# Earlier start of the expert-value stage, run inside the tail of the hidden-block loop, with the residual accumulator at a new SBUF offset

A Trainium2 kernel in raw Bass, reviewed for correctness before it was run.

## The reference

~~~python
import math
import jax, jax.numpy as jnp
from jax import lax
import numpy as np
D_MODEL = 1024
BATCH = 1
SEQ = 1024
DEPTH = 1
DEC_BATCH = 8
DEC_SEQ = 8
PAST_LEN = 2048
PAGE_SIZE = 128
MIX_A = 512
A_GROUPS = 4
A_GW = MIX_A // A_GROUPS
CHUNK = 128
N_HEADS = 8
N_KV = 2
HEAD_DIM = 64
GQA = N_HEADS // N_KV
MIX_B = N_HEADS * HEAD_DIM
WINDOW = 128
IN_COLS = 2 * MIX_A + (N_HEADS + 2 * N_KV) * HEAD_DIM
REL_BUCKETS = 32
REL_MAX_EXACT = REL_BUCKETS // 2
REL_MAX_DIST = 128
N_MEM = 256
MEM_HEADS = 4
MEM_HEAD_DIM = 128
MEM_INNER = MEM_HEADS * MEM_HEAD_DIM
PEER_HEADS = 8
PEER_KEYS = 128
PEER_N = PEER_KEYS * PEER_KEYS
PEER_HALF = 128
PEER_QDIM = 2 * PEER_HALF
PEER_TOPK = 16
PEER_BLOCK = 128
EPS = 1e-6
kernel_name = 'hymba_gmlp_swa_peer_step'
def rms_norm(x, g):
    xf = x.astype(jnp.float32)
    y = xf * lax.rsqrt(jnp.mean(xf * xf, axis=-1, keepdims=True) + EPS)
    return (y * g.astype(jnp.float32)).astype(x.dtype)
def layer_norm_groups(v, g, b):
    vf = v.astype(jnp.float32).reshape(v.shape[:-1] + (A_GROUPS, A_GW))
    mu = jnp.mean(vf, axis=-1, keepdims=True)
    var = jnp.mean(jnp.square(vf - mu), axis=-1, keepdims=True)
    y = (vf - mu) * lax.rsqrt(var + EPS)
    y = y * g.astype(jnp.float32).reshape(A_GROUPS, A_GW) + b.astype(jnp.float32).reshape(A_GROUPS, A_GW)
    return y.astype(v.dtype)
def t5_bucket(d):
    n = jnp.maximum(d, 0)
    nf = jnp.maximum(n, 1).astype(jnp.float32)
    large = REL_MAX_EXACT + (jnp.log(nf / REL_MAX_EXACT) / math.log(REL_MAX_DIST / REL_MAX_EXACT)
                             * (REL_BUCKETS - REL_MAX_EXACT)).astype(jnp.int32)
    large = jnp.minimum(large, REL_BUCKETS - 1)
    return jnp.where(n < REL_MAX_EXACT, n, large)
def rel_bias_logits(d, rel_bias):
    b = rel_bias[t5_bucket(d)]
    return jnp.moveaxis(b, -1, 0).reshape((N_KV, GQA) + d.shape).astype(jnp.float32)
def attend_sink(q, k, v, bias, mask, sink):
    s = jnp.einsum('...qkgd,...skd->...kgqs', q, k).astype(jnp.float32) / math.sqrt(HEAD_DIM) + bias
    s = jnp.where(mask, s, -1e30)
    sk = sink.astype(jnp.float32).reshape(N_KV, GQA, 1, 1)
    m = jnp.maximum(jnp.max(s, axis=-1, keepdims=True), sk)
    p = jnp.exp(s - m)
    p = p / (jnp.sum(p, axis=-1, keepdims=True) + jnp.exp(sk - m))
    return jnp.einsum('...kgqs,...skd->...qkgd', p.astype(v.dtype), v)
def mix_inputs(x, norm_g, w_in, ln_g, ln_b):
    xn = rms_norm(x, norm_g)
    h = xn @ w_in
    z = jax.nn.gelu(h[..., :2 * MIX_A])
    u = z[..., :MIX_A]
    v = layer_norm_groups(z[..., MIX_A:], ln_g, ln_b)
    r = h[..., 2 * MIX_A:]
    lead = x.shape[:-1]
    q = r[..., :MIX_B]
    k = r[..., MIX_B:MIX_B + N_KV * HEAD_DIM].reshape(lead + (N_KV, HEAD_DIM))
    vb = r[..., MIX_B + N_KV * HEAD_DIM:].reshape(lead + (N_KV, HEAD_DIM))
    return u, v, q, k, vb
def spatial_gate_prompt(v, w_s, b_s):
    B, S = v.shape[:2]
    vc = v.reshape(B, S // CHUNK, CHUNK, A_GROUPS, A_GW)
    wm = w_s * jnp.tril(jnp.ones((CHUNK, CHUNK), w_s.dtype))
    out = jnp.einsum('gts,bcsgd->bctgd', wm, vc) + b_s.T[None, None, :, :, None]
    return out.reshape(B, S, A_GROUPS, A_GW)
def spatial_gate_sample(v, w_s, b_s):
    L = v.shape[1]
    wm = (w_s * jnp.tril(jnp.ones((CHUNK, CHUNK), w_s.dtype)))[:, :L, :L]
    return jnp.einsum('gts,bsgd->btgd', wm, v) + b_s[:, :L].T[None, :, :, None]
def swa_prompt(q, k, v, rel_bias, sink):
    B, S = q.shape[:2]
    nb = S // WINDOW
    qb = q.reshape(B, nb, WINDOW, N_KV, GQA, HEAD_DIM)
    kb = k.reshape(B, nb, WINDOW, N_KV, HEAD_DIM)
    vb = v.reshape(B, nb, WINDOW, N_KV, HEAD_DIM)
    padw = ((0, 0), (1, 0), (0, 0), (0, 0), (0, 0))
    kk = jnp.concatenate([jnp.pad(kb[:, :-1], padw), kb], axis=2)
    vv = jnp.concatenate([jnp.pad(vb[:, :-1], padw), vb], axis=2)
    qi = jnp.arange(WINDOW)[:, None] + WINDOW
    kj = jnp.arange(2 * WINDOW)[None, :]
    d = qi - kj
    band = (d >= 0) & (d < WINDOW)
    mask = band[None] & ((jnp.arange(nb)[:, None, None] > 0) | (kj[None] >= WINDOW))
    o = attend_sink(qb, kk, vv, rel_bias_logits(d, rel_bias), mask[None, :, None, None], sink)
    return o.reshape(B, S, MIX_B)
def swa_sample(q, k_new, v_new, k_buf, v_buf, rel_bias, sink):
    N, L = q.shape[:2]
    wb = k_buf.shape[1]
    kk = jnp.concatenate([k_buf, k_new], axis=1)
    vv = jnp.concatenate([v_buf, v_new], axis=1)
    d = (wb + jnp.arange(L))[:, None] - jnp.arange(wb + L)[None, :]
    mask = (d >= 0) & (d < WINDOW)
    qh = q.reshape(N, L, N_KV, GQA, HEAD_DIM)
    o = attend_sink(qh, kk, vv, rel_bias_logits(d, rel_bias), mask, sink)
    return o.reshape(N, L, MIX_B), kk[:, -wb:], vv[:, -wb:]
def mix_outputs(x, u, s, o_b, g_a, g_b, w_out):
    y_a = u * s.reshape(u.shape)
    y = jnp.concatenate([rms_norm(y_a, g_a), rms_norm(o_b, g_b)], axis=-1) @ w_out
    return x + y
def memory_kv(mem, g_src, w_mk, w_mv):
    N, M = mem.shape[:2]
    mn = rms_norm(mem, g_src)
    mk = (mn @ w_mk).reshape(N, M, MEM_HEADS, MEM_HEAD_DIM)
    mv = (mn @ w_mv).reshape(N, M, MEM_HEADS, MEM_HEAD_DIM)
    return mk, mv
def memory_attn(x, g, w_mq, w_mo, mk, mv):
    N, L = x.shape[:2]
    q = (rms_norm(x, g) @ w_mq).reshape(N, L, MEM_HEADS, MEM_HEAD_DIM)
    s = jnp.einsum('nlhd,nmhd->nhlm', q, mk).astype(jnp.float32) / math.sqrt(MEM_HEAD_DIM)
    p = jax.nn.softmax(s, axis=-1).astype(mv.dtype)
    o = jnp.einsum('nhlm,nmhd->nlhd', p, mv).reshape(N, L, MEM_INNER)
    return x + o @ w_mo
def peer_ffn(x, g, w_q, keys, e_u, e_v):
    N, L, D = x.shape
    xn = rms_norm(x, g).reshape(N * L, D)
    T = N * L
    nblk = -(-T // PEER_BLOCK)
    xb = jnp.pad(xn, ((0, nblk * PEER_BLOCK - T), (0, 0))).reshape(nblk, PEER_BLOCK, D)
    def one_block(xt):
        q = (xt @ w_q).reshape(PEER_BLOCK, PEER_HEADS, 2, PEER_HALF)
        s = jnp.einsum('thpc,hpnc->thpn', q, keys).astype(jnp.float32)
        s1, i1 = lax.top_k(s[:, :, 0], PEER_TOPK)
        s2, i2 = lax.top_k(s[:, :, 1], PEER_TOPK)
        cand = (s1[..., :, None] + s2[..., None, :]).reshape(PEER_BLOCK, PEER_HEADS, PEER_TOPK * PEER_TOPK)
        cidx = (i1[..., :, None] * PEER_KEYS + i2[..., None, :]).reshape(PEER_BLOCK, PEER_HEADS, PEER_TOPK * PEER_TOPK)
        sc, pos = lax.top_k(cand, PEER_TOPK)
        eidx = jnp.take_along_axis(cidx, pos, axis=-1)
        gate = jax.nn.softmax(sc, axis=-1)
        act = jax.nn.gelu(jnp.einsum('thkd,td->thk', e_u[eidx], xt).astype(jnp.float32))
        w = (gate * act).astype(xt.dtype)
        return jnp.einsum('thk,thkd->td', w, e_v[eidx])
    out = lax.map(one_block, xb).reshape(nblk * PEER_BLOCK, D)[:T].reshape(N, L, D)
    return x + out
def setup_inputs(seed: int = 0) -> dict:
    key = jax.random.key(seed)
    ks = jax.random.split(key, 32)
    f32 = jnp.float32
    def nrm(k, shape, scale):
        return jax.random.normal(k, shape, f32) * scale
    def gain(k, shape):
        return 1.0 + 0.01 * jax.random.normal(k, shape, f32)
    w_buf = min(WINDOW, PAST_LEN)
    D = D_MODEL
    return {
        'x_prompt': nrm(ks[0], (BATCH, SEQ, D), 1.0),
        'x_sample': nrm(ks[1], (DEC_BATCH, DEC_SEQ, D), 1.0),
        'mem_prompt': nrm(ks[2], (BATCH, N_MEM, D), 1.0),
        'cache_swa_k': nrm(ks[3], (DEPTH, DEC_BATCH, w_buf, N_KV, HEAD_DIM), 1.0),
        'cache_swa_v': nrm(ks[4], (DEPTH, DEC_BATCH, w_buf, N_KV, HEAD_DIM), 1.0),
        'cache_mem_k': nrm(ks[5], (DEPTH, DEC_BATCH, N_MEM, MEM_HEADS, MEM_HEAD_DIM), 1.0),
        'cache_mem_v': nrm(ks[6], (DEPTH, DEC_BATCH, N_MEM, MEM_HEADS, MEM_HEAD_DIM), 1.0),
        'norm_mix_g': gain(ks[7], (DEPTH, D)),
        'w_in': nrm(ks[8], (DEPTH, D, IN_COLS), D ** -0.5),
        'ln_v_g': gain(ks[9], (DEPTH, MIX_A)),
        'ln_v_b': nrm(ks[10], (DEPTH, MIX_A), 0.01),
        'spatial_w': nrm(ks[11], (DEPTH, A_GROUPS, CHUNK, CHUNK), CHUNK ** -0.5),
        'spatial_b': gain(ks[12], (DEPTH, A_GROUPS, CHUNK)),
        'attn_sinks': nrm(ks[13], (DEPTH, N_HEADS), 0.5),
        'rel_bias': nrm(ks[14], (REL_BUCKETS, N_HEADS), 0.5),
        'norm_a_out_g': gain(ks[15], (DEPTH, MIX_A)),
        'norm_b_out_g': gain(ks[16], (DEPTH, MIX_B)),
        'w_out': nrm(ks[17], (DEPTH, MIX_A + MIX_B, D), (MIX_A + MIX_B) ** -0.5),
        'norm_mem_g': gain(ks[18], (DEPTH, D)),
        'norm_memsrc_g': gain(ks[19], (DEPTH, D)),
        'w_mq': nrm(ks[20], (DEPTH, D, MEM_INNER), D ** -0.5),
        'w_mk': nrm(ks[21], (DEPTH, D, MEM_INNER), D ** -0.5),
        'w_mv': nrm(ks[22], (DEPTH, D, MEM_INNER), D ** -0.5),
        'w_mo': nrm(ks[23], (DEPTH, MEM_INNER, D), MEM_INNER ** -0.5),
        'norm_ffn_g': gain(ks[24], (DEPTH, D)),
        'peer_wq': nrm(ks[25], (DEPTH, D, PEER_HEADS * PEER_QDIM), D ** -0.5),
        'peer_keys': nrm(ks[26], (DEPTH, PEER_HEADS, 2, PEER_KEYS, PEER_HALF), PEER_HALF ** -0.5),
        'peer_u': nrm(ks[27], (DEPTH, PEER_N, D), D ** -0.5),
        'peer_v': nrm(ks[28], (DEPTH, PEER_N, D), PEER_HEADS ** -0.5),
        'norm_final_g': gain(ks[29], (D,)),
    }
def reference(x_prompt, x_sample, mem_prompt, cache_swa_k, cache_swa_v, cache_mem_k, cache_mem_v,
              norm_mix_g, w_in, ln_v_g, ln_v_b, spatial_w, spatial_b, attn_sinks, rel_bias,
              norm_a_out_g, norm_b_out_g, w_out, norm_mem_g, norm_memsrc_g, w_mq, w_mk, w_mv, w_mo,
              norm_ffn_g, peer_wq, peer_keys, peer_u, peer_v, norm_final_g):
    hp, hs = x_prompt, x_sample
    swa_k_p, swa_v_p, mem_k_p, mem_v_p = [], [], [], []
    swa_k_s, swa_v_s, chunk_v_s = [], [], []
    for l in range(DEPTH):
        u, v, q, k, vb = mix_inputs(hp, norm_mix_g[l], w_in[l], ln_v_g[l], ln_v_b[l])
        s_gate = spatial_gate_prompt(v, spatial_w[l], spatial_b[l])
        o_b = swa_prompt(q, k, vb, rel_bias, attn_sinks[l])
        hp = mix_outputs(hp, u, s_gate, o_b, norm_a_out_g[l], norm_b_out_g[l], w_out[l])
        swa_k_p.append(k[:, -WINDOW:])
        swa_v_p.append(vb[:, -WINDOW:])
        mk, mv = memory_kv(mem_prompt, norm_memsrc_g[l], w_mk[l], w_mv[l])
        mem_k_p.append(mk)
        mem_v_p.append(mv)
        hp = memory_attn(hp, norm_mem_g[l], w_mq[l], w_mo[l], mk, mv)
        hp = peer_ffn(hp, norm_ffn_g[l], peer_wq[l], peer_keys[l], peer_u[l], peer_v[l])
        u, v, q, k, vb = mix_inputs(hs, norm_mix_g[l], w_in[l], ln_v_g[l], ln_v_b[l])
        s_gate = spatial_gate_sample(v, spatial_w[l], spatial_b[l])
        o_b, kbuf, vbuf = swa_sample(q, k, vb, cache_swa_k[l], cache_swa_v[l], rel_bias, attn_sinks[l])
        hs = mix_outputs(hs, u, s_gate, o_b, norm_a_out_g[l], norm_b_out_g[l], w_out[l])
        swa_k_s.append(kbuf)
        swa_v_s.append(vbuf)
        chunk_v_s.append(v)
        hs = memory_attn(hs, norm_mem_g[l], w_mq[l], w_mo[l], cache_mem_k[l], cache_mem_v[l])
        hs = peer_ffn(hs, norm_ffn_g[l], peer_wq[l], peer_keys[l], peer_u[l], peer_v[l])
    y_prompt = rms_norm(hp, norm_final_g)
    y_sample = rms_norm(hs, norm_final_g)
    return (y_prompt, y_sample, jnp.stack(swa_k_p), jnp.stack(swa_v_p), jnp.stack(mem_k_p), jnp.stack(mem_v_p),
            jnp.stack(swa_k_s), jnp.stack(swa_v_s), jnp.stack(chunk_v_s))
_drawn_inputs = setup_inputs
def setup_inputs(seed=0):
    import zlib
    import numpy as np
    out = dict(_drawn_inputs(seed))
    spreads = {}
    factors = {'norm_mix_g': 3.422,
     'ln_v_g': 16.742,
     'ln_v_b': 14.809,
     'spatial_b': 5.39,
     'attn_sinks': 8.0,
     'norm_a_out_g': 4.485,
     'norm_b_out_g': 5.056,
     'norm_mem_g': 8.0,
     'norm_memsrc_g': 5.642,
     'norm_ffn_g': 23.897,
     'norm_final_g': 34.319}
    for name, (base, spread) in spreads.items():
        noise = np.random.default_rng([zlib.crc32(name.encode()), seed]).standard_normal(out[name].shape)
        drawn = base * np.exp(spread * noise) if base else spread * noise
        out[name] = __import__('jax').numpy.asarray(drawn.astype(out[name].dtype))
    for name, factor in factors.items():
        out[name] = (out[name] * factor).astype(out[name].dtype)
    return out
~~~

## The kernel before

This version passed the check below.

Parts that the change does not touch are left out, as marked.

~~~python
import numpy as np
import concourse.bass as bass
from concourse import mybir
from concourse.alu_op_type import AluOpType as ALU
F32 = mybir.dt.float32
F32R = mybir.dt.float32r
U32 = mybir.dt.uint32
ACT = mybir.ActivationFunctionType
AX = mybir.AxisListType
D = 1024
DC = D // 128
SEQ, DEC_B, DEC_L = 1024, 8, 8
SAMPLE = DEC_B * DEC_L
T = SEQ + SAMPLE
NT = SEQ // 128
GRP = 4
NH, NKV, HD = 8, 2, 64
MIXC = 512
KV = NKV * HD
IN_COLS = 2 * MIXC + NH * HD + 2 * KV
Q0, K0 = 2 * MIXC, 2 * MIXC + NH * HD
WIN = 128
SKEYS = WIN + DEC_L
NMEM, MH, MD = 256, 4, 128
MW = MH * MD
PH, PK, TOPK = 8, 128, 16
HK = PH * TOPK
NEG = -1e30
GONE = -3.0e38
EPS = 1e-6
BUCKETS = 32
TOEP = 384
TG = [(0, 364), (364, 364), (728, 360)]
NG = len(TG)
NQB = 2 * PH
NB = NQB + PK
SELECT0 = NQB + 2
PICK = 5
PICKED = SELECT0 + PICK * (NT + 1)
GATE0 = PICKED + 2
QUADS = T // 4
GATE1 = GATE0 + QUADS // 4
HALF = 16
QUAD = 4
TURN = NB - QUAD
NQUAD = PK // QUAD
OGRP = 2 * (NT + 1)
O_BANKS = 6
C_ID, C_FLIP, C_TRIL, C_BD, C_IOTA, C_OH, C_MASK, C_ROW = 0, 128, 256, 384, 448, 576, 960, 1344
C_W = C_ROW + SAMPLE
def width(t):
    return SAMPLE if isinstance(t, int) and t == NT else 128
def hymba_step_kernel(nc, x, mem, kTc, vc, mkTc, mvc, swa_k_old, swa_v_old, gains, rows, final, w_in, w_out,
                      wsT, wsS, sbias, sbiasS, rel, sinks, w_mq, w_mk, w_mv, w_mo, wq, keysT, u_t, v_w,
                      consts, y, swa_kp, swa_vp, mem_k, mem_v, swa_ks, swa_vs, chunk_v):
    toep_d = nc.dram_tensor("toeplitz_rows", [NH, TOEP], F32).ap()
    x3_d = nc.dram_tensor("x_before_peer", [T, D], F32).ap()
    hid_d = nc.dram_tensor("hidden_after_gelu", [PK, 128, T], F32).ap()
    gates_d = nc.dram_tensor("gates", [QUADS // HALF, 128, PK, 4 * HALF], F32).ap()
    base0 = nc.sbuf_base
    end = nc.sbuf_usable_end
    cursor = [base0]
    def sb(name, shape, dt=F32):
        size = int(np.prod(shape[1:])) * 4
        at = (cursor[0] + 31) // 32 * 32
        cursor[0] = at + size
        assert cursor[0] <= end, (name, cursor[0] - end)
        return nc.alloc_sbuf_tensor_at(name, shape, dt, offset=at)
    cst = sb("cst", [128, C_W])
    gain = sb("gain", [128, 6, DC])
    half = sb("half", [128, 8])
    ssq = sb("ssq", [128, 16])
    rst = sb("rst", [128, 16])
    var = sb("var", [128, 16])
    zero8 = sb("zero8", [128, 8])
    ident = cst[:, C_ID:C_ID + 128]
    common = cursor[0]
    xres = sb("xres", [128, NT + 1, D])
    xn = sb("xn", [128, D])
    xT = sb("xT", [128, DC, 128])
    sq = sb("sq", [128, D])
    sink = sb("sink", [128, NH])
    ab = cursor[0]
    win = sb("win", [128, DC, IN_COLS])
    wout = sb("wout", [128, DC, D])
    bias = sb("bias", [128, NH, 2 * WIN])
    kv = sb("kv", [128, NT + 1, 2 * KV])
    kTa = sb("kTa", [128, 2 * WIN])
    ktile = sb("ktile", [128, KV])
    z = sb("z", [128, 2 * MIXC])
    qT = sb("qT", [128, 4, 128])
    sc = sb("sc", [128, NH, 2 * WIN])
    PT = sb("PT", [128, NH, 2, 128])
    yA = sb("yA", [128, 2 * MIXC])
    yT = sb("yT", [128, DC, 128])
    vln = sb("vln", [128, MIXC])
    lnrow = sb("lnrow", [128, 2, MIXC])
    wsTs = sb("wsTs", [128, GRP, 128])
    wsSs = sb("wsSs", [SAMPLE, GRP, SAMPLE])
    sbs = sb("sbs", [128, GRP])
    sbsS = sb("sbsS", [SAMPLE, GRP])
    bnst = sb("bnst", [128, GRP, 6])
    bnag = sb("bnag", [128, GRP, 2])
    lnr = sb("lnr", [128, GRP])
    mx = sb("mx", [128, 4, NH])
    den = sb("den", [128, 2, NH])
    relS = sb("relS", [BUCKETS, NH])
    toepS = PT[0:NH, :, :, :].rearrange("p a b c -> p (a b c)")[:, 0:TOEP]
    hank = sc
    kTc_s = sb("kTc_s", [128, DEC_B, WIN])
    cursor[0] = ab
    vc_s = sb("vc_s", [128, DEC_B, KV])
    vnew = sb("vnew", [DEC_L, DEC_B, KV])
# ... lines 114 to 118 left out
    oTs = sb("oTs", [HD, 512])
    next_w = cursor[0]
    assert next_w + 2 * DC * MW * 4 <= ab + DC * IN_COLS * 4
    cursor[0] = ab
    mkT = sb("mkT", [128, MH, NMEM])
    mkv = sb("mkv", [128, 2, 2, MW])
    qTm = sb("qTm", [128, MH, 128])
    PTb = sb("PTb", [128, MH, 2, 128])
    Pm = sb("Pm", [128, MH, NMEM])
    mxb = sb("mxb", [128, 4, MH])
    assert cursor[0] <= next_w
    cursor[0] = next_w
    wmk = sb("wmk", [128, DC, MW])
    wmv = sb("wmv", [128, DC, MW])
    mkTc_s = sb("mkTc_s", [128, DEC_B, MH, NMEM])
    mvc_s = sb("mvc_s", [128, DEC_B, 2, MW])
    wmq = sb("wmq", [128, DC, MW])
    wmo = sb("wmo", [128, MH, D])
    oTb = sb("oTb", [128, MH, 128])
    xf = wmk[:, 0:2, :].rearrange("p a (b t) -> p (a b) t", t=128)
    xnc = wmk[:, 2:4, :].rearrange("p a b -> p (a b)")
    cursor[0] = common
    gs = sb("gs", [128, 2, PK, 4 * HALF])
    oneA = sb("oneA", [128, 2, 4, 128], F32R)
    plain = sb("plain", [128, 2, 4, 128])
    oneB = sb("oneB", [128, 2, 4, 2, 128], F32R)
    after_g = cursor[0]
    cursor[0] = common
    skey = sb("skey", [128, NT + 2, 2 * PH, PK])
    assert cursor[0] <= after_g
    cursor[0] = after_g
    xh = sb("xh", [128, DC, T], F32R)
    xl = sb("xl", [128, DC, T], F32R)
    after_x = cursor[0]
    ur = sb("ur", [128, 2, D])
    uh = sb("uh", [128, 2, D], F32R)
    ul = sb("ul", [128, 2, D], F32R)
    hid = sb("hid", [128, 2, T])
    at_sel = cursor[0]
    kys = sb("kys", [128, 2 * PH, PK])
    cursor[0] = at_sel
    selT = sb("selT", [128, 3, T])
    at_v16 = cursor[0]
    v16 = sb("v16", [128, 2 * PH, TOPK])
    i16 = sb("i16", [128, 2 * PH, TOPK], U32)
    top = sb("top", [128, PH, TOPK])
    pos = sb("pos", [128, PH, TOPK], U32)
    prow = sb("prow", [128, 2, HK], U32)
    i16f = sb("i16f", [128, PH, TOPK])
    sel = sb("sel", [128, 2, 3, HK])
    gsum = sb("gsum", [128, 2, PH])
    after_small = cursor[0]
    cursor[0] = at_v16
    gh = sb("gh", [128, T], F32R)
    assert cursor[0] <= after_small
    cursor[0] = common
    vr = sb("vr", [128, 2, D])
    act_in = sb("act_in", [128, 2, T])
    gate_in = sb("gate_in", [128, 2, T])
    vh0 = sb("vh0", [128, QUAD, D], F32R)
    vl0 = sb("vl0", [128, QUAD, D], F32R)
    w0a = sb("w0a", [128, 2, 2 * T], F32R)
    fgain = sb("fgain", [128, D])
    stack = sb("stack", [128, SAMPLE])
    assert cursor[0] <= after_g
    cursor[0] = after_g
    vh1 = sb("vh1", [128, QUAD, D], F32R)
    vl1 = sb("vl1", [128, QUAD, D], F32R)
    w1 = sb("w1", [128, QUAD, 2 * T], F32R)
    assert cursor[0] <= after_x
    acc = sb("acc", [128, NT + 1, D])
    w0b = sb("w0b", [128, 2, 2 * T], F32R)
    vh, vl = (vh0, vh1), (vl0, vl1)
    def wboth(par, j):
        return w1[:, j, :] if par else (w0a, w0b)[j // 2][:, j % 2, :]
    O_ORDER = [NT] + list(range(NT))
    Y_ORDER = [0, 1, 2, 3, NT, 4, 5, 6, 7]
    def slot(t):
        return (t + 1) % (NT + 1)
    cursor[0] = common
    yo = sb("yo", [128, 2, D])
    ysq = sb("ysq", [128, D])
    ps = nc.alloc_psum_tensor("ps", [128, 8, 512], F32)
    def banks(a, n):
        return ps[:, a:a + n, :].rearrange("p a b -> p (a b)")
    sems = {}
    def sem(name):
        if name not in sems:
            sems[name] = nc.alloc_semaphore(name)
        return sems[name]
    def need(e, name, value):
        if not (isinstance(value, int) and value <= 0):
            e.wait_ge(sem(name), value)
    class Chain:
        def __init__(self, e, name):
            self.e, self.name, self.base, self.k, self.off = e, name, 0, 0, 0
        def __call__(self, ins):
            self.mark(ins)
            self.wait()
        def mark(self, ins):
            ins.then_inc(sem(self.name), 1)
            self.k += 1
        def wait(self):
            self.e.wait_ge(sem(self.name), self.off + (self.base + self.k))
        def enter(self, i, start, per):
            self.base += self.k - start * per
            self.k = 0
            self.off, self.per = i * per, per
        def leave(self, end):
            assert self.k == self.per, (self.name, self.k, self.per)
            self.base += end * self.per
            self.k, self.off = 0, 0
    class Drained:
        def __init__(self, e):
            self.e = e
        def __call__(self, ins):
            self.e.drain()
        def mark(self, ins):
            pass
        def wait(self):
            self.e.drain()
    SEEN = []
    def seen(e, name):
        e.sem_inc(sem(name), 1)
        if name not in SEEN:
            SEEN.append(name)
    def wide(ap, n):
        return ap.unsqueeze(len(ap.shape)).to_broadcast([*ap.shape, n])
    CONSTS_IN = 16 * 3
    def known(t, v):
        return isinstance(t, int) and t == v
    LAST = NT
    def pe_transposes(src, dst, p, done):
        for dc in range(DC):
            i = nc.tensor.transpose(dst[:, dc * 128:dc * 128 + p], src[0:p, dc * 128:(dc + 1) * 128],
                                    ident[0:p, 0:p])
        i.then_inc(sem(done), 1)
# ... lines 256 to 735 left out
    ORD = [0, NT] + list(range(1, NT))
# ... lines 737 to 1016 left out
    def h_pe(e):
# ... lines 1018 to 1039 left out
        gating(NT, 4)
        for g in range(GATE1, NB):
            hidden_block(e, g, g)
    def split_high(e, g):
# ... lines 1044 to 1046 left out
    def quad_gates(n, part):
        return ps[:, 4 + 2 * (n % 2):6 + 2 * (n % 2), :].rearrange("p b (t s j) -> p s j (b t)", t=2, s=2)[:, part, :, :]
    def kept(n):
        s = n % HALF * 4
        return gs[:, n // HALF % 2, :, s:s + 4]
    def gates_high(e, n):
        hf = n // HALF
        e.wait_ge(sem("c_g"), n + 1)
        if n % HALF == 0 and hf >= 2:
            e.wait_ge(sem(f"gates_out_{hf % 2}"), hf // 2 * 16)
        nc.scalar.activation(kept(n), quad_gates(n, 0), ACT.Copy).then_inc(sem("c_ghi"), 1)
    def operand_high(e, n):
        e.wait_ge(sem("c_plain"), n + 1)
        need(e, "c_g", n - 1)
        for k in range(4):
            tok = slice(4 * n + k, 4 * n + k + 1)
            i = nc.scalar.activation(oneB[:, n % 2, k, 0, :], plain[:, n % 2, k, :], ACT.Copy, scale=gh[:, tok].bitcast(F32))
        i.then_inc(sem("c_high"), 1)
    def picks_kept(e, t):
        p = width(t)
        e.wait_ge(sem("c_selt"), t + 1)
        nc.scalar.activation(selT[:, :, cols(t)], ps[:, 6, 0:384].rearrange("p (a b) -> p a b", a=3)[:, :, 0:p],
                             ACT.Copy).then_inc(sem("c_selT"), 1)
        e.wait_ge(sem("c_selT"), t + 1)
        e.sem_inc(sem("c_selT_turn"), 1)
    def operand_next(e, n):
        if n + 2 < QUADS:
            operand_high(e, n + 2)
    def gates_out(e, hf):
        e.wait_ge(sem("c_free"), (hf + 1) * HALF)
        e.dma_start(gates_d[hf], gs[:, hf % 2, :, :]).then_inc(sem(f"gates_out_{hf % 2}"), 16)
    def h_act(e):
        e.sem_inc(sem("c_selT_turn"), 1)
        for g in range(NB):
            for k, (o, w) in enumerate(TG):
                e.wait_ge(sem("hidden"), g * NG + k + 1)
                if k == 0 and g >= 2:
                    if g - 2 < NQB:
                        e.wait_ge(sem("keys_mm"), (g - 1) * 3)
                    else:
                        e.wait_ge(sem(f"hid_out_{g % 2}"), (g - NQB) // 2 * 16)
                if GATE0 <= g < GATE1:
                    gates_high(e, (g - GATE0) * 4 + k)
                    operand_next(e, (g - GATE0) * 4 + k)
                nc.scalar.activation(hid[:, g % 2, o:o + w], ps[:, h_bank(g, k), 0:w],
                                     ACT.Copy if g < NQB else ACT.Gelu_apprx_tanh).then_inc(sem("gelu"), 1)
                if k == 0 and GATE0 + 4 <= g <= GATE1 and (g - GATE0) % 4 == 0:
                    gates_out(e, (g - GATE0) // 4 - 1)
            if g + 2 < NB:
                split_high(e, g + 2)
            if GATE0 <= g < GATE1:
                gates_high(e, (g - GATE0) * 4 + 3)
                operand_next(e, (g - GATE0) * 4 + 3)
            t, j = divmod(g - SELECT0, PICK)
            if 0 <= t <= NT and j == 3:
                p = width(t)
                e.wait_ge(sem("c_cen"), t + 1)
                nc.scalar.activation(sel[0:p, t % 2, 2, :], sel[0:p, t % 2, 2, :], ACT.Exp).then_inc(sem("c_exp"), 1)
            if 1 <= t <= NT and j == PICK - 1:
                picks_kept(e, t - 1)
            if g == PICKED:
                picks_kept(e, NT)
                nc.scalar.activation(gh[:], selT[:, 2, :], ACT.Copy).then_inc(sem("gh_ready"), 1)
            if g == PICKED + 1:
                operand_high(e, 0)
                operand_high(e, 1)
            if g > TURN:
                expert_high(e, g - TURN - 1)
    def split_low(e, g):
        e.wait_ge(sem("u_hi"), g + 1)
        nc.gpsimd.tensor_tensor(ul[:, g % 2, :], ur[:, g % 2, :], uh[:, g % 2, :].bitcast(F32), ALU.subtract).then_inc(sem("u_lo"), 1)
    def h_pool(e):
        for g in range(2, NB):
            split_low(e, g)
    def top16(ch, out16, idx16, vals, cnt):
        for k in range(cnt):
            nc.vector.max(out16[:, k, 0:8], vals[:, k, :])
        ch.wait()
        for k in range(cnt):
            nc.vector.max_index(idx16[:, k, 0:8], out16[:, k, 0:8], vals[:, k, :])
        ch.wait()
        for k in range(cnt):
            nc.vector.match_replace(out=vals[:, k, :], in_to_replace=out16[:, k, 0:8], in_values=vals[:, k, :], imm_value=GONE)
        ch.wait()
        for k in range(cnt):
            nc.vector.max(out16[:, k, 8:16], vals[:, k, :])
        ch.wait()
        for k in range(cnt):
            nc.vector.max_index(idx16[:, k, 8:16], out16[:, k, 8:16], vals[:, k, :])
        ch.wait()
    def picks(e, ch, t, between):
        p = width(t)
        own = skey[0:p, t + 1, :, :]
        flat = own.rearrange("p c n -> p (c n)")
        spare = skey[0:p, t, :, :].rearrange("p c n -> p (c n)")
        cand = flat.rearrange("p (h n) -> p h n", h=PH)
        top16(ch, v16[0:p], i16[0:p], own, 2 * PH)
        between()
        v16v = v16[0:p, :, :].rearrange("p (h s) k -> p h s k", s=2)
        i16v = i16[0:p, :, :].rearrange("p (h s) k -> p h s k", s=2)
        ch(nc.vector.tensor_tensor(flat.rearrange("p (h a b) -> p h a b", h=PH, a=TOPK), wide(v16v[:, :, 0, :], TOPK),
                                   v16v[:, :, 1, :].unsqueeze(2).to_broadcast([p, PH, TOPK, TOPK]), ALU.add))
        top16(ch, top[0:p], pos[0:p], cand, PH)
        need(e, "c_selt", t - 1)
        g2 = sel[0:p, t % 2, 2, :].rearrange("p (h k) -> p h k", h=PH)
        nc.vector.tensor_tensor(g2, top[0:p, :, :], top[0:p, :, 0:1].to_broadcast([p, PH, TOPK]), ALU.subtract).then_inc(sem("c_cen"), 1)
        posf = pos[0:p, :, :].rearrange("p a b -> p (a b)")
        nc.vector.tensor_scalar(prow[0:p, 0, :], posf, 4, None, ALU.logical_shift_right)
        nc.vector.tensor_copy(i16f[0:p, :, :], i16v[:, :, 1, :])
        ch(nc.vector.tensor_scalar(prow[0:p, 1, :], posf, 15, None, ALU.bitwise_and))
        iota16 = cst[0:p, C_IOTA:C_IOTA + TOPK].unsqueeze(1).to_broadcast([p, HK, TOPK])
        for s_, where, keys in ((0, flat, i16v[:, :, 0, :]), (1, spare, i16f[0:p, :, :])):
            slots = where.rearrange("p (c a) -> p c a", a=TOPK)
            heads = where.rearrange("p (h k a) -> p h k a", h=PH, k=TOPK)
            ch(nc.vector.tensor_tensor(slots, iota16, wide(prow[0:p, s_, :], TOPK), ALU.is_equal))
            ch(nc.vector.tensor_tensor(heads, heads, keys.unsqueeze(2).to_broadcast([p, PH, TOPK, TOPK]), ALU.mult))
            ch(nc.vector.tensor_reduce(sel[0:p, t % 2, s_, :], slots, AX.X, ALU.add))
    def softmaxed(e, ch, t):
        p = width(t)
        g2 = sel[0:p, t % 2, 2, :].rearrange("p (h k) -> p h k", h=PH)
        e.wait_ge(sem("c_exp"), t + 1)
        ch(nc.vector.tensor_reduce(gsum[0:p, 0, :], g2, AX.X, ALU.add))
        ch(nc.vector.reciprocal(gsum[0:p, 1, :], gsum[0:p, 0, :]))
        ch(nc.vector.tensor_tensor(g2, g2, wide(gsum[0:p, 1, :], TOPK), ALU.mult))
        e.sem_inc(sem("c_sel"), 1)
    def h_dve(e, ch):
        e.wait_ge(sem("x3_out"), (NT + 1) * 16)
        for n in range(3 * NQB):
            c, q = divmod(n, 3)
            e.wait_ge(sem("keys_mm"), n + 1)
            if q < 2:
                nc.vector.tensor_copy(skey[:, 1 + 4 * q:5 + 4 * q, c, :],
                                      ps[:, 4 + n % 4, :].rearrange("p (t k) -> p t k", t=4)).then_inc(sem("keys_sb"), 1)
# ... lines 1180 to 1192 left out
            if n >= 2:
                e.wait_ge(sem("c_high"), n - 1)
            nc.vector.tensor_tensor(plain[:, n % 2, :, :], iota.unsqueeze(1).to_broadcast([128, 4, 128]),
                                    wide(selT[:, 1, tok], 128), ALU.is_equal).then_inc(sem("c_plain"), 1)
            nc.vector.tensor_tensor(oneA[:, n % 2, :, :], iota.unsqueeze(1).to_broadcast([128, 4, 128]),
                                    wide(selT[:, 0, tok], 128), ALU.is_equal)
            e.wait_ge(sem("c_plain"), n + 1)
            nc.vector.tensor_tensor(oneB[:, n % 2, :, 1, :], plain[:, n % 2, :, :], wide(selT[:, 2, tok], 128),
                                    ALU.mult).then_inc(sem("c_low"), 1)
        def gates_low(n):
            e.wait_ge(sem("c_ghi"), n + 1)
            nc.vector.tensor_tensor(kept(n), kept(n), quad_gates(n, 1), ALU.add).then_inc(sem("c_free"), 1)
        operands(0)
        operands(1)
        for n in range(QUADS):
            if n + 2 < QUADS:
                operands(n + 2)
            gates_low(n)
    def output_quad(e, qd, par):
        e.wait_ge(sem("v_lo"), (qd + 1) * QUAD)
        e.wait_ge(sem("w_lo"), (qd + 1) * QUAD)
        for k in range(OGRP):
            t, h = O_ORDER[k // 2], k % 2
            if known(qd, 0) and k < O_BANKS:
                if k == 0:
                    e.wait_ge(sem("gelu"), NB * NG)
            else:
                e.wait_ge(sem("added"), qd * OGRP + k - O_BANKS + 1)
            c = slice(h * 512, (h + 1) * 512)
            if t == NT:
                parts = [(wboth(par, b)[:, SEQ:SEQ + 2 * SAMPLE], v_[par][:, b, c]) for b in range(QUAD) for v_ in (vh, vl)]
            else:
                low = T + SAMPLE + t * 128
                parts = [(wboth(par, b)[:, o:o + 128], v_[par][:, b, c])
                         for b in range(QUAD) for o, v_ in ((t * 128, vh), (low, vh), (t * 128, vl))]
            mm_sum(ps[:, k % O_BANKS, :], parts, "output")
            if known(qd, NQUAD - 1) and k == 9:
                sample_summed(e)
    def sample_summed(e):
        e.wait_ge(sem("added"), (NQUAD - 1) * OGRP + 2)
        e.wait_ge(sem("stacked"), 1)
        for h in range(2):
            i = nc.tensor.matmul(ps[0:SAMPLE, 6 + h, :], stack[:, :], acc[:, slot(NT), h * 512:(h + 1) * 512], start=True, stop=True)
        i.then_inc(sem("s_sum"), 1)
    def o_pe(e):
        output_quad(e, 0, 0)
        output_quad(e, 1, 1)
        with e.Fori(2, NQUAD - 2, 2) as qd:
            output_quad(e, qd, 0)
            output_quad(e, qd + 1, 1)
        output_quad(e, NQUAD - 2, 0)
        output_quad(e, NQUAD - 1, 1)
    def expert_high(e, b):
        qd, j = divmod(b, QUAD)
        par = qd % 2
        e.wait_ge(sem(f"v_in_{b % 2}"), (b // 2 + 1) * 16)
        if b == 0:
            e.wait_ge(sem("c_g"), QUADS)
        if qd == 1 and j == 0:
            e.wait_ge(sem("hidden"), NB * NG)
        if qd >= 2:
            e.wait_ge(sem("output"), (qd - 1) * OGRP)
        nc.scalar.activation(vh[par][:, j, :], vr[:, b % 2, :], ACT.Copy).then_inc(sem("v_hi"), 1)
        e.wait_ge(sem("gated"), b + 1)
        nc.scalar.activation(wboth(par, j)[:, 0:T], act_in[:, b % 2, :], ACT.Copy).then_inc(sem("w_hi"), 1)
    def o_act(e):
        for b in range(NB - TURN - 1, PK):
            expert_high(e, b)
        for i, t in enumerate(Y_ORDER):
            p = width(t)
            if t == NT:
                e.wait_ge(sem("s_whole"), 2)
            else:
                e.wait_ge(sem("added"), (NQUAD - 1) * OGRP + 2 * t + 4)
            need(e, "y_rstd", i)
            if i == 0:
                e.wait_ge(sem("w_lo"), PK)
            nc.scalar.activation(ysq[0:p, :], acc[0:p, slot(t), :], ACT.Square, accum_out=ssq[0:p, 0:1]).then_inc(sem("y_ssq"), 1)
    def o_pool(e, ch):
        for i, t in enumerate(Y_ORDER):
            p = width(t)
            e.wait_ge(sem("y_ssq"), i + 1)
            need(e, "y_scaled", i)
            rsqrt_mean(ch, ssq[0:p, 0:1], rst[0:p, 0:1], 1.0 / D, p, 0, 1).then_inc(sem("y_rstd"), 1)
    def expert(e, b):
        qd, j = divmod(b, QUAD)
        par = qd % 2
        e.wait_ge(sem(f"act_in_{b % 2}"), (b // 2 + 1) * 16)
        e.wait_ge(sem(f"gate_in_{b % 2}"), (b // 2 + 1) * 16)
        nc.vector.tensor_tensor(act_in[:, b % 2, :], act_in[:, b % 2, :], gate_in[:, b % 2, :], ALU.mult).then_inc(sem("gated"), 1)
        e.wait_ge(sem("v_hi"), b + 1)
        nc.vector.tensor_tensor(vl[par][:, j, :], vr[:, b % 2, :], vh[par][:, j, :].bitcast(F32), ALU.subtract).then_inc(sem("v_lo"), 1)
        e.wait_ge(sem("w_hi"), b + 1)
        w = wboth(par, j)
        nc.vector.tensor_tensor(w[:, T:T + SAMPLE], act_in[:, b % 2, SEQ:T], w[:, SEQ:T].bitcast(F32), ALU.subtract)
        nc.vector.tensor_tensor(w[:, T + SAMPLE:2 * T], act_in[:, b % 2, 0:SEQ], w[:, 0:SEQ].bitcast(F32), ALU.subtract).then_inc(sem("w_lo"), 1)
    def summed(e, qd, k):
        t, h = O_ORDER[k // 2], k % 2
        c = slice(h * 512, h * 512 + 512)
        e.wait_ge(sem("output"), qd * OGRP + k + 1)
        if qd == 0 and k in (0, 4, 12):
            part = (0, 4, 12).index(k)
            e.wait_ge(sem(f"acc_in_{part}"), 32 if part == 0 else 16)
        nc.vector.tensor_tensor(acc[:, slot(t), c], acc[:, slot(t), c], ps[:, k % O_BANKS, :], ALU.add).then_inc(sem("added"), 1)
    def scaled_out(e, i):
        t = Y_ORDER[i]
        p = width(t)
        if i == 0:
            e.wait_ge(sem("final_gain_in"), 16)
        e.wait_ge(sem("y_rstd"), i + 1)
        if i >= 2:
            e.wait_ge(sem(f"y_out_{i % 2}"), i // 2 * 16)
        nc.vector.scalar_tensor_tensor(yo[0:p, i % 2, :], acc[0:p, slot(t), :], rst[0:p, 0:1], fgain[0:p, :],
                                       op0=ALU.mult, op1=ALU.mult).then_inc(sem("y_scaled"), 1)
    def o_dve(e):
        e.wait_ge(sem("c_g"), QUADS)
        for b in range(QUAD):
            expert(e, b)
        e.wait_ge(sem("u_lo"), NB)
        nc.vector.memset(acc[SAMPLE:128, slot(NT), :], 0.0)
        nc.vector.tensor_tensor(stack[:, :], ident[:, 0:SAMPLE], ident[:, SAMPLE:128], ALU.add).then_inc(sem("stacked"), 1)
        e.wait_ge(sem("stacked"), 1)
        cuts = (0, 4, 9, 13, OGRP)
        for qd in range(NQUAD - 1):
            for j in range(QUAD):
                expert(e, (qd + 1) * QUAD + j)
                for k in range(cuts[j], cuts[j + 1]):
                    summed(e, qd, k)
        for k in range(2):
            summed(e, NQUAD - 1, k)
        for i, t in enumerate(Y_ORDER):
            if t == NT:
                e.wait_ge(sem("s_sum"), 1)
# ... lines 1326 to 1333 left out
    with nc.Block() as block:
# ... lines 1335 to 1420 left out
        def _(sp):
# ... lines 1422 to 1446 left out
            sp.wait_ge(sem("a_kvsb"), (NT + 1) * 2)
            load(swa_vs[:, WIN - DEC_L:WIN, :].rearrange("b l c -> b l c"), kv[0:SAMPLE, NT, KV:2 * KV], "v_new_out")
            load(swa_ks[:, WIN - DEC_L:WIN, :], kv[0:SAMPLE, NT, 0:KV], "kv_out")
            load(swa_kp, kv[:, NT - 1, 0:KV], "kv_out")
            load(swa_vp, kv[:, NT - 1, KV:2 * KV], "kv_out")
            sp.wait_ge(sem("a_qmm"), NT + 1)
            load(vc_s[:], vc, "s_in")
            sp.wait_ge(sem("v_new_out"), 16)
            load(vnew[:], swa_vs[:, WIN - DEC_L:WIN, :].rearrange("b l c -> l b c"), "s_vnew")
            sp.wait_ge(sem("a_pv"), NT)
            load(memx(0), mem[0:128, :], "mem_in_0")
            load(memx(1), mem[128:256, :], "mem_in_1")
            load(wmk[:], w_mk, "m_w_in")
            load(wmv[:], w_mv, "m_w_in")
            sp.wait_ge(sem("a_vln"), NT + 1)
            load(chunk_v, vln[0:SAMPLE, :], "kv_out")
            sp.wait_ge(sem("swa_old_out"), 32)
            sp.wait_ge(sem("kv_out"), 64)
            sp.wait_ge(sem("a_xmid"), (NT + 1) * 2)
            sp.wait_ge(sem("m_xn"), 2)
            load(wmq[:], w_mq, "w_in_2")
            load(mkTc_s[:], mkTc, "s_k_in")
            load(wmo[:], w_mo, "w_out_in")
            load(mvc_s[:], mvc, "s_in")
            sp.wait_ge(sem("m_kv"), 4)
            load(mem_k.rearrange("(m p) c -> p m c", p=128), mkv[:, :, 0, :], "mem_out")
            load(mem_v.rearrange("(m p) c -> p m c", p=128), mkv[:, :, 1, :], "mem_out")
            def block_in(g):
                if g >= 2:
                    sp.wait_ge(sem("u_lo"), g - 1)
                if g < NQB:
                    load(ur[:, g % 2, :].rearrange("p (c k) -> p c k", c=DC), wq[:, :, g * 128:(g + 1) * 128], f"u_in_{g % 2}")
                else:
                    load(ur[:, g % 2, :], u_t[:, g - NQB, :], f"u_in_{g % 2}")
            for i, t in enumerate(ORD):
                sp.wait_ge(sem("b_xmid"), (i + 1) * 2)
                load(x3_d[t * 128:t * 128 + width(t), :], xres[0:width(t), t, :], "x3_out")
                if t == NT:
                    sp.wait_ge(sem("b_pv"), i + 1)
                    block_in(0)
                    block_in(1)
            sp.wait_ge(sem("mem_out"), 32)
            load(kys[:], keysT, "keys_in")
            def expert_in(b):
                if b == 0:
                    halves = QUADS // HALF
                    sp.wait_ge(sem("c_g"), QUADS)
                    sp.wait_ge(sem("gates_out_0"), (halves + 1) // 2 * 16)
                    sp.wait_ge(sem("gates_out_1"), halves // 2 * 16)
                if b >= 2:
                    sp.wait_ge(sem("v_lo"), b - 1)
                load(vr[:, b % 2, :], v_w[:, b, :], f"v_in_{b % 2}")
                if b < 2:
                    sp.wait_ge(sem(f"hid_out_{b}"), 16)
                else:
                    sp.wait_ge(sem("w_lo"), b - 1)
                load(act_in[:, b % 2, :], hid_d[b], f"act_in_{b % 2}")
                if b >= 2:
                    sp.wait_ge(sem("gated"), b - 1)
                load(gate_in[:, b % 2, :].rearrange("p (h t) -> p h t", t=4 * HALF), gates_d[:, :, b, :].rearrange("h p t -> p h t"), f"gate_in_{b % 2}")
            for g in range(NB):
                if g + 2 < NB:
                    block_in(g + 2)
                if g >= NQB:
                    sp.wait_ge(sem("gelu"), (g + 1) * NG)
                    load(hid_d[g - NQB], hid[:, g % 2, :], f"hid_out_{g % 2}")
                if g >= TURN:
                    expert_in(g - TURN)
            def acc_in(t, n, part):
                load(acc[:, slot(t):slot(t) + n, :], x3_d[t * 128:(t + n) * 128, :].rearrange("(t p) d -> p t d", p=128), f"acc_in_{part}")
            sp.wait_ge(sem("u_lo"), NB)
            load(acc[0:SAMPLE, slot(NT), :], x3_d[SEQ:T, :], "acc_in_0")
            acc_in(0, 1, 0)
            sp.wait_ge(sem("hidden"), NB * NG)
            acc_in(1, 4, 1)
            load(fgain[:], final.partition_broadcast(128), "final_gain_in")
            for k in range(2):
                sp.wait_ge(sem(f"hid_out_{k}"), PK // 2 * 16)
            acc_in(5, NT - 5, 2)
            for b in range(NB - TURN, PK):
                expert_in(b)
            for i, t in enumerate(Y_ORDER):
                sp.wait_ge(sem("y_scaled"), i + 1)
                load(y[t * 128:t * 128 + width(t), :], yo[0:width(t), i % 2, :], f"y_out_{i % 2}")
            sp.wait_ge(sem("y_out_0"), (NT // 2 + 1) * 16)
            sp.wait_ge(sem("y_out_1"), NT // 2 * 16)
            for name in SEEN:
                sp.wait_ge(sem(name), 3 * (NT + 1))
def bucket_constants():
    c = np.zeros((128, C_W), np.float32)
    i = np.arange(128)
    c[:, C_ID:C_ID + 128] = np.eye(128)
    c[:, C_FLIP:C_FLIP + 128] = np.eye(128)[::-1]
    c[:, C_TRIL:C_TRIL + 128] = i[:, None] <= i[None, :]
    s = np.arange(SAMPLE)
    c[:SAMPLE, C_BD:C_BD + SAMPLE] = (s[:, None] // DEC_L == s[None, :] // DEC_L) & (s[:, None] <= s[None, :])
    c[:, C_IOTA:C_IOTA + 128] = i
    exact = BUCKETS // 2
    for m in range(TOEP):
        d = 2 * WIN - 1 - m
        if 0 <= d < WIN:
            large = exact + int(np.float32(np.log(np.float32(max(d, 1)) / np.float32(exact)))
                                / np.float32(np.log(WIN / exact)) * np.float32(BUCKETS - exact))
            c[d if d < exact else min(large, BUCKETS - 1), C_OH + m] = 1.0
        else:
            c[:NH, C_MASK + m] = NEG
    c[:DEC_L, C_ROW:C_ROW + SAMPLE] = np.arange(DEC_L)[:, None] == s[None, :] % DEC_L
    return c
def chunked(w):
    return np.ascontiguousarray(w.reshape(-1, 128, w.shape[-1]).transpose(1, 0, 2))
def by_chunk(v):
    return v.reshape(-1, 128).T
def laid_out(inp):
    a = {k: np.asarray(v) for k, v in inp.items()}
    l0 = {k: v[0] for k, v in a.items()}
    w = a["w_in"][0]
    q = w[:, Q0:K0].reshape(D, NKV, 4, HD).transpose(0, 2, 1, 3).reshape(D, NH * HD)
    gains = np.zeros((128, 6, DC), np.float32)
    gains[:, 0] = by_chunk(l0["norm_mix_g"])
    gains[:, 1] = by_chunk(np.concatenate([l0["norm_a_out_g"], l0["norm_b_out_g"]]))
    gains[:, 2] = by_chunk(l0["norm_mem_g"])
    gains[:, 3] = by_chunk(l0["norm_memsrc_g"])
    gains[:, 4] = by_chunk(l0["norm_ffn_g"])
    wsT = l0["spatial_w"].transpose(2, 0, 1)
    r = lambda k: l0[k].reshape(DEC_B, WIN, KV)
    return dict(
        x=np.concatenate([a["x_prompt"].reshape(SEQ, D), a["x_sample"].reshape(SAMPLE, D)]),
        mem=a["mem_prompt"].reshape(NMEM, D),
        kTc=r("cache_swa_k").transpose(2, 0, 1), vc=r("cache_swa_v").transpose(1, 0, 2),
        mkTc=l0["cache_mem_k"].transpose(3, 0, 2, 1),
        mvc=l0["cache_mem_v"].reshape(DEC_B, 2, 128, MW).transpose(2, 0, 1, 3),
        swa_k_old=r("cache_swa_k"), swa_v_old=r("cache_swa_v"),
        gains=gains, rows=np.stack([l0["ln_v_g"], l0["ln_v_b"]]), final=a["norm_final_g"].reshape(1, D),
        w_in=chunked(np.concatenate([w[:, :Q0], q, w[:, K0:]], axis=1)), w_out=chunked(l0["w_out"]),
        wsT=wsT, wsS=np.tile(wsT[:DEC_L, :, :DEC_L], (DEC_B, 1, DEC_B)),
        sbias=l0["spatial_b"].T, sbiasS=np.tile(l0["spatial_b"].T[:DEC_L], (DEC_B, 1)),
        rel=a["rel_bias"], sinks=a["attn_sinks"].reshape(1, NH),
        w_mq=chunked(l0["w_mq"]), w_mk=chunked(l0["w_mk"]), w_mv=chunked(l0["w_mv"]), w_mo=chunked(l0["w_mo"]),
        wq=chunked(l0["peer_wq"]), keysT=l0["peer_keys"].reshape(2 * PH, PK, 128).transpose(2, 0, 1),
        u_t=l0["peer_u"].reshape(PK, PK, DC, 128).transpose(3, 1, 2, 0).reshape(128, PK, D),
        v_w=l0["peer_v"].reshape(PK, PK, D), consts=bucket_constants())
OUTS = dict(y=(T, D), swa_kp=(WIN, KV), swa_vp=(WIN, KV), mem_k=(NMEM, MW), mem_v=(NMEM, MW),
            swa_ks=(DEC_B, WIN, KV), swa_vs=(DEC_B, WIN, KV), chunk_v=(SAMPLE, MIXC))
def kernel(**inputs):
    import concourse.bacc as bacc
    from concourse.bass_utils import run_bass_kernel_spmd
    nc = bacc.Bacc("TRN2", target_bir_lowering=False, num_devices=1)
    arrays = {k: np.ascontiguousarray(v) for k, v in laid_out(inputs).items()}
    args = {k: nc.dram_tensor(k, v.shape, mybir.dt.from_np(v.dtype), kind="ExternalInput").ap() for k, v in arrays.items()}
    outs = {k: nc.dram_tensor("out_" + k, s, F32, kind="ExternalOutput").ap() for k, s in OUTS.items()}
# ... lines 1597 to 1605 left out
~~~

## The change

The first quad of expert-value blocks is loaded and split soon after the last gate quad has been stored, instead of at the very end of the hidden loop. `TURN` becomes `GATE1 + 3`, so blocks 0 to 3 are handled during hidden blocks 136 to 140, and the remaining blocks follow in the output stage. The accumulator is placed at `after_x`, so that clearing part of it no longer touches the split activations that the last hidden matmuls still read.

~~~diff
--- before.py
+++ after.py
@@ -41,9 +41,9 @@
 QUADS = T // 4
 GATE1 = GATE0 + QUADS // 4
 HALF = 16
 QUAD = 4
-TURN = NB - QUAD
+TURN = GATE1 + 3
 NQUAD = PK // QUAD
 OGRP = 2 * (NT + 1)
 O_BANKS = 6
 C_ID, C_FLIP, C_TRIL, C_BD, C_IOTA, C_OH, C_MASK, C_ROW = 0, 128, 256, 384, 448, 576, 960, 1344
@@ -185,8 +185,9 @@
     vh1 = sb("vh1", [128, QUAD, D], F32R)
     vl1 = sb("vl1", [128, QUAD, D], F32R)
     w1 = sb("w1", [128, QUAD, 2 * T], F32R)
     assert cursor[0] <= after_x
+    cursor[0] = after_x
     acc = sb("acc", [128, NT + 1, D])
     w0b = sb("w0b", [128, 2, 2 * T], F32R)
     vh, vl = (vh0, vh1), (vl0, vl1)
     def wboth(par, j):
@@ -1109,9 +1110,9 @@
                 nc.scalar.activation(gh[:], selT[:, 2, :], ACT.Copy).then_inc(sem("gh_ready"), 1)
             if g == PICKED + 1:
                 operand_high(e, 0)
                 operand_high(e, 1)
-            if g > TURN:
+            if TURN < g <= TURN + QUAD:
                 expert_high(e, g - TURN - 1)
     def split_low(e, g):
         e.wait_ge(sem("u_hi"), g + 1)
         nc.gpsimd.tensor_tensor(ul[:, g % 2, :], ur[:, g % 2, :], uh[:, g % 2, :].bitcast(F32), ALU.subtract).then_inc(sem("u_lo"), 1)
@@ -1255,9 +1256,9 @@
         nc.scalar.activation(vh[par][:, j, :], vr[:, b % 2, :], ACT.Copy).then_inc(sem("v_hi"), 1)
         e.wait_ge(sem("gated"), b + 1)
         nc.scalar.activation(wboth(par, j)[:, 0:T], act_in[:, b % 2, :], ACT.Copy).then_inc(sem("w_hi"), 1)
     def o_act(e):
-        for b in range(NB - TURN - 1, PK):
+        for b in range(QUAD, PK):
             expert_high(e, b)
         for i, t in enumerate(Y_ORDER):
             p = width(t)
             if t == NT:
@@ -1509,9 +1510,9 @@
                     block_in(g + 2)
                 if g >= NQB:
                     sp.wait_ge(sem("gelu"), (g + 1) * NG)
                     load(hid_d[g - NQB], hid[:, g % 2, :], f"hid_out_{g % 2}")
-                if g >= TURN:
+                if TURN <= g < TURN + QUAD:
                     expert_in(g - TURN)
             def acc_in(t, n, part):
                 load(acc[:, slot(t):slot(t) + n, :], x3_d[t * 128:(t + n) * 128, :].rearrange("(t p) d -> p t d", p=128), f"acc_in_{part}")
             sp.wait_ge(sem("u_lo"), NB)
@@ -1522,9 +1523,9 @@
             load(fgain[:], final.partition_broadcast(128), "final_gain_in")
             for k in range(2):
                 sp.wait_ge(sem(f"hid_out_{k}"), PK // 2 * 16)
             acc_in(5, NT - 5, 2)
-            for b in range(NB - TURN, PK):
+            for b in range(QUAD, PK):
                 expert_in(b)
             for i, t in enumerate(Y_ORDER):
                 sp.wait_ge(sem("y_scaled"), i + 1)
                 load(y[t * 128:t * 128 + width(t), :], yo[0:width(t), i % 2, :], f"y_out_{i % 2}")
~~~

## The check

The check is the build for the chip, then a run in the instruction-level simulator with its race detector on. The run must end, and the outputs must be finite and agree with the reference within bounds. The ways it can end:

A. it passes
B. a data race: two accesses to the same memory (SBUF, PSUM or DRAM) that nothing orders, a PSUM bank conflict among them
C. a semaphore race: a wait that different increments can meet, or an increment or clear that is not ordered with a wait and can change what the wait sees
D. deadlock or hang: instructions wait on each other for ever, whether the build finds the cycle, the simulator stops, or the run times out
E. NaN or inf turns up in an output or on the way
F. wrong values: finite, but they differ from the reference by more than the check allows
G. a read of memory that was never written or still holds another tile's data, or an access out of bounds
H. the build refuses the kernel: no space, an operand or instruction that the hardware rules do not allow, or a check of the builder such as low-precision accumulation
I. the chip stops the program with an error

## The review, before the run

Numbers used: T = 1088, QUADS = 272, NB = 144, GATE0 = 65, GATE1 = 133. `TURN` goes from 140 to 136.

**Trip counts.** SP runs `expert_in(0..3)` at g = 136..139. ScalarE runs `expert_high(0..3)` at g = 137..140. Both then continue with `range(QUAD, PK)`, so each of the 128 blocks is handled once and in order. The pairing of `hid_out_{b}` with block parity is unchanged.

**Deadlock.**
- SP at g = 136 issues `block_in(138)`, waits for gelu 137·3, stores hid, then issues `expert_in(0)`. For b = 0 and 1 this waits only on finished gate work and an old `hid_out`.
- ScalarE at g = 137 needs `u_in` for block 139, which SP issues at g = 137 after `expert_in(0)`. That call needs nothing later from ScalarE.
- `expert_in(2)` at g = 138 waits for `v_lo`, `w_lo` and `gated` ≥ 1. These come from `expert(0)` on DVE, which waits for the `v_hi` and `w_hi` of `expert_high(0)`, and that call precedes the gelu of 138 that SP has already waited for.
- `expert_in(3)` needs `expert_high(1)` at g = 138, which is also earlier. No cycle appears.
- The last `gates_out` is issued at g = 133, before SP waits for it.

**First expert buffers.** `vr`, `act_in`, `gate_in`, `vh0`, `vl0` and `w0a` lie over `gs`, `oneA`, `plain` and `oneB`. `expert_in(0)` waits for `c_g` = 272 and for all 9 + 8 gate stores. DVE and ScalarE also wait for `c_g`. Safe.

**Accumulator placement, which deserves the least trust.** Relative to `after_x`:
- ur is 0–8192, uh to 16384, ul to 24576, hid to 33280.
- selT runs to 46336, gh is 46336–50688, and the small buffers end at 54080.

`vh1`, `vl1` and `w1` end 2048 bytes short of `after_x`, so the old acc slot 0 covered the tail of `xl`. Previously `expert(3)` followed every gelu, so the DVE memset of `acc[SAMPLE:128, slot(NT), :]` was late enough. Now `expert(3)` can finish at g = 140, and `u_lo` = NB says nothing about the last hidden matmuls. With the old address the memset would race with PE.

The added `cursor[0] = after_x` removes that overlap. Slots 0 and 1 are now exactly `ur`, whose ScalarE and Pool reads are covered by `u_lo` = NB.
- Slots 2–5 cover uh and ul. `acc_in(1, 4, 1)` follows `hidden` = NB·NG.
- Slots 6–8 cover hid and the start of selT. `acc_in(5, ...)` follows both `hid_out` counts and, through `expert_in(0)`, `c_g`.

**w0b.** It is now 36864–54272, over selT, gh and the small buffers, but not hid. Its first write is `expert_high(2)` at g = 139. Every selT and gh reader feeds `c_high` or `c_low`, some of them through `c_plain` or `gh_ready`, and PE waits for `c_high` and `c_low` before `c_g` = 272. Safe.

**Odd-quad buffers.** `vh1`, `vl1` and `w1` lie over `xh` and `xl`. `expert_high(4)` still waits for `hidden` = NB·NG, and the DVE writes follow `v_hi` or `w_hi`. Safe.

**Reuse in flight.** `vr` is guarded by `v_lo`, `act_in` by `w_lo` and `gate_in` by `gated`. The load of `hid_d[2]` has no explicit store wait, but ScalarE waited on much later `hid_out` counts before the gelu that SP saw. Blocks from 4 on follow the full `hid_out` waits.

**PSUM.** PE's first output still follows all hidden blocks and the wait for `gelu` NB·NG. The banks are unchanged.

**Space.** The peak is about 6080 + 151552 + 54272 = 211904 bytes plus the base, against 211712 for the same stage before. The SBUF page of the Trainium skill gives roughly 208 KiB usable (212992), so it should fit with a base under about 1 KiB.

**Numerics and uninitialised reads.** The arithmetic is the same. Partitions 64–127 of acc slot 0 are still cleared, and `stacked` is waited for before use.

Chances: A 87%, B 5%, C 1%, D 2%, E 0.5%, F 1%, G 0.5%, H 3%, I 0%.

Forecast: A

## The result

The version passed the check. It also gave the right result on a Trainium2 chip.

## An earlier try

An earlier version of this change failed with a data race:

~~~text
RaceCondition: Single-core race (core 0)
READ(xl_113) without proper synchronization with prior op WRITE(acc_140) which is DVE instruction #2864, but this READ is only synchronized with DVE instructions through #2860.
Prior Instruction I-9936 : DVE Memset wait:S[u_lo]>=144 out=[dt.float32@acc_140_set+589824:[[9216, 64], [1, 1024]]] mode=Const constant=0 
Current Instruction I-20790 :  PE Matmult out=[dt.float32@ps_set+1536:[[4096, 128], [1, 364]]] in=[dt.float32r@xl_113_set+7980:[[8704, 128], [1, 364]], dt.float32r@uh_115_set+896:[[2048, 128], [1, 128]]] start_tensor_calc=False stop_tensor_calc=False tile_size=(128, 128) tile_position=(0, 0) 
~~~

From that version to this one:

~~~diff
--- before.py
+++ after.py
@@ -180,18 +180,19 @@
     w0a = sb("w0a", [128, 2, 2 * T], F32R)
     fgain = sb("fgain", [128, D])
     stack = sb("stack", [128, SAMPLE])
     assert cursor[0] <= after_g
     cursor[0] = after_g
     vh1 = sb("vh1", [128, QUAD, D], F32R)
     vl1 = sb("vl1", [128, QUAD, D], F32R)
     w1 = sb("w1", [128, QUAD, 2 * T], F32R)
     assert cursor[0] <= after_x
+    cursor[0] = after_x
     acc = sb("acc", [128, NT + 1, D])
     w0b = sb("w0b", [128, 2, 2 * T], F32R)
     vh, vl = (vh0, vh1), (vl0, vl1)
     def wboth(par, j):
         return w1[:, j, :] if par else (w0a, w0b)[j // 2][:, j % 2, :]
     O_ORDER = [NT] + list(range(NT))
     Y_ORDER = [0, 1, 2, 3, NT, 4, 5, 6, 7]
     def slot(t):
         return (t + 1) % (NT + 1)
~~~

## Which parts matter

Each of these was run through the same check:

- the change without its part at lines 45 to 45 (from `TURN = NB - QUAD`) of the kernel before: read memory that it had not written, or went out of bounds ("RuntimeError: Attempt to read data for sbuf tensor vh0_132 (id: 89) accessed memory that's potentially conflicting with /   - gs_107 (line 68, ")
- the change without its part at lines 189 to 189 (from `acc = sb("acc", [128, NT + 1, D])`) of the kernel before: failed with a data race ("RaceCondition: Single-core race (core 0) / READ(xl_113) without proper synchronization with prior op WRITE(acc_140) which is DVE instruction #2864, but this READ is only synchronized with DVE instructions through #2860. / Prior Instruction I-9936 : DVE Memset wait:S[u_lo]>=144 out=[dt.float32@acc_140_set+589824:[[9216, 64], [1, 1024]]] mode=Const constant=0 ")
- the change without its part at lines 1113 to 1113 (from `if g > TURN:`) of the kernel before: deadlocked ("DeadlockException: Deadlock detected! / simulate(): machine quiescent with 42 timeline(s) still parked — deadlock: /   core 0 I-20858: parked on DeviceAcquire { device: Engine { engine: PE, component: WAIT_STAGE }, role: OTHER, parts: DeviceParts { mask: 65535, mode: 0 } }")

## Why

Starting the expert stage earlier moves expert loads, ScalarE copies and DVE writes further forward into the hidden loop. Three runs show what happens without some of the changed lines.

**The accumulator against the last hidden matmuls.** `vh1`, `vl1` and `w1` take 16384 + 16384 + 34816 = 67584 bytes, while `xh` and `xl` take 69632. At its old place `acc` therefore began 2048 bytes before `after_x`, inside the end of `xl`.

DVE clears `acc[SAMPLE:128, slot(NT), :]` after `expert(e, b)` for b = 0..3 and after `e.wait_ge(sem("u_lo"), NB)`. Neither wait says that PE has finished reading `xl`. With `TURN` at 140, `expert_high(3)` ran in `o_act`, after every gelu, so the clear came late enough. With `TURN` at 136 it runs at g = 140, and the clear can come while hidden blocks are still open.

The earlier try, and the run without the part at line 189, both report this race: the DVE memset of `acc_140` against a PE read of `xl_113`. The read starts at element 7980 and spans 364 elements. The old `acc` covered `xl` elements 8192 to 8703, so the two overlap from 8192.

`cursor[0] = after_x` puts slots 0 and 1 exactly on `ur`. By the lines shown, `u_lo` = 144 follows the Pool reads of `ur`, and Pool waits for `u_hi` first. Slots 2 to 5 are loaded after `sp.wait_ge(sem("hidden"), NB * NG)`, and slots 6 to 8 also after the `hid_out` waits.

**The block count on ScalarE.** `if TURN < g <= TURN + QUAD:` runs blocks 0 to 3 at g = 137..140, and `range(QUAD, PK)` continues at 4. With `TURN` left at 140, g ends at 143, so only blocks 0 to 2 run. ScalarE then goes on with block 4, whose `v_hi` increment is the fourth and satisfies DVE's wait for block 3. DVE would read `vh0[:, 3, :]`, which was never written. That run was refused on a read of `vh0_132` that conflicts with `gs_107`, which fits.

**The upper bound.** With `if g > TURN:` kept, ScalarE runs `expert_high(4)` at the end of g = 141, before the gelus of g = 142. Its first wait is `v_in_0` ≥ 48, and only 32 arrive from blocks 0 and 2. On SP, `expert_in(4)` stands after the loop, and the loop at g = 142 waits for gelu ≥ 429. ScalarE, which must give those gelus, is already waiting for SP. That run deadlocked; the part of its message that is printed names only a parked PE instruction, so the cycle is read from the code. The `hidden` = 432 wait that follows in the same call is not needed for the cycle; whether PE could have met it depends on `h_bank` and `hidden_block`, which are not shown.

**The lower bound.** `gates_out(e, 16)` is issued at g = 133, and `expert_in(0)` at g = 136 comes after `gelu` ≥ 411. So the gate stores that SP waits for are already issued. `w0b` lies over `selT`, `gh` and the small buffers; its first write is at g = 139, after `expert_high(0)` waited for `c_g` = 272.

**Not settled.** The new bounds of SP's in-loop test, of `o_act` and of SP's last loop were not left out one at a time (not run). Values of `TURN` other than 136 and 140 were not run. `split_high` and the body of `hidden_block` are not shown, so ScalarE's read of `ur` is inferred from the use of `u_hi`, and PE's operands rest on the tool message.

## On a chip

A simulator pass alone is no proof for a chip. Here the result also reports a right answer on a Trainium2 chip. No chip timing is shown, so whether the earlier start saves time is open.

## The review in hindsight

The forecast was right, and it rested on the decisive step. The review counted the bytes, found that `vh1`, `vl1` and `w1` "end 2048 bytes short of `after_x`", and saw that "`expert(3)` can finish at g = 140, and `u_lo` = NB says nothing about the last hidden matmuls". Its sentence "With the old address the memset would race with PE" is what the earlier try and the run without line 189 both report. It then went over the tenants of the new address slot by slot instead of stopping at the one repaired overlap.

The trip counts were also checked on both SP and ScalarE. The run with `TURN` left at 140 shows that this mattered.

There is a small slip in the space count. "Against 211712 for the same stage before" names the wrong stage. 211712 is the end of the selection buffers (6080 + 151552 + 54080). The output stage before ended at 209856, 2048 bytes below the new 211904. The space forecast was left depending on the SBUF base, and the passing build settled it.

## What to carry to other kernels

When a stage is moved earlier, check every buffer it writes against the older tenants of the same bytes, including small overlaps that were safe only because the write used to come last. A wait that frees one old tenant need not cover its neighbour: `u_lo` covered `ur` but not `xl`. When a loop's work is divided at a new trip, move the bounds on every engine together; here, leaving one part of the change out gave an unwritten read in one run and a deadlock in another.
